# A change to a kernel

A Trainium2 kernel in Tile. Each change is traced through the code before it is run; then its result is given, and at the end why.

## The inputs

From the reference program:

~~~python
D_MODEL = 1024
BATCH = 1
SEQ = 512
DEPTH = 2
MLA_HEADS = 8
QK_NOPE_DIM = 64
QK_ROPE_DIM = 32
QK_HEAD_DIM = QK_NOPE_DIM + QK_ROPE_DIM
V_HEAD_DIM = 64
Q_LORA_RANK = 384
KV_LORA_RANK = 256
ROPE_THETA = 10000.0
Q_BLOCK = 128
RWKV_HEAD_DIM = 64
RWKV_HEADS = 4
RWKV_WIDTH = RWKV_HEADS * RWKV_HEAD_DIM
DECAY_LORA = 64
AAA_LORA = 64
GATE_LORA = 128
MV_LORA = 32
GN_EPS = 64e-5
CONV_WIDTH = 256
CONV_K = 3
D_FF = 4 * D_MODEL
N_BRANCH = 3
NORM_EPS = 1e-6
GATE_COLS = N_BRANCH * D_MODEL
MLA_COLS = Q_LORA_RANK + KV_LORA_RANK + QK_ROPE_DIM
RWKV_COLS = 3 * RWKV_WIDTH + DECAY_LORA + AAA_LORA + GATE_LORA
CONV_COLS = 3 * CONV_WIDTH
IN_COLS = GATE_COLS + MLA_COLS + RWKV_COLS + CONV_COLS
kernel_name = 'hybrid_mla_rwkv7_shortconv_block'
~~~

The reference program's inputs, by name, type and shape:

~~~text
x: float32 [1, 512, 1024]
positions: int32 [1, 512]
attn_norm: float32 [2, 1024]
w_in: float32 [2, 1024, 5536]
mla_q_a_norm: float32 [2, 384]
mla_wq_b: float32 [2, 384, 768]
mla_kv_a_norm: float32 [2, 256]
mla_wkv_b: float32 [2, 256, 1024]
mla_q_norm: float32 [2, 96]
mla_k_norm: float32 [2, 96]
mla_w_o: float32 [2, 512, 1024]
rwkv_mu: float32 [2, 1024]
rwkv_w0: float32 [2, 256]
rwkv_w2: float32 [2, 64, 256]
rwkv_a0: float32 [2, 256]
rwkv_a2: float32 [2, 64, 256]
rwkv_g2: float32 [2, 128, 256]
rwkv_k_k: float32 [2, 256]
rwkv_k_a: float32 [2, 256]
rwkv_r_k: float32 [2, 4, 64]
rwkv_ln_w: float32 [2, 256]
rwkv_ln_b: float32 [2, 256]
rwkv_w_o: float32 [2, 256, 1024]
rwkv_v1: float32 [1, 1024, 32]
rwkv_v_mu: float32 [1, 32]
rwkv_v0: float32 [1, 256]
rwkv_v2: float32 [1, 32, 256]
conv_w: float32 [2, 3, 256]
conv_w_o: float32 [2, 256, 1024]
w_out: float32 [2, 1024, 1024]
mlp_norm: float32 [2, 1024]
w_up: float32 [2, 1024, 4096]
w_down: float32 [2, 4096, 1024]
~~~

## The kernel

This version passes the check below. Parts that the changes do not touch are left out, as marked.

~~~python
import math
import numpy as np
import concourse.bass as bass
from concourse import mybir
F32 = mybir.dt.float32
F32R = mybir.dt.float32r
BF16 = mybir.dt.bfloat16
I32 = mybir.dt.int32
AF = mybir.ActivationFunctionType
ALU = mybir.AluOpType
AX = mybir.AxisListType
PSUM = bass.MemoryType.PSUM
P = 128
T = 512
D = 1024
NL = 2
NB = T // P
KD = D // P
DFF = 4096
RW = 256
C = 64
EPS = 1e-6
GN_EPS = 64e-5
HD = 96
SM_SCALE = HD ** -0.5
DECAY_C = math.exp(-0.5)
FC = {"ss": 9, "pk": 16, "am": (50, 40), "tri0": 6, "tri1": 10, "join0": 22, "join1": 9, "join2": 8, "in1": 9, "py": 2,
      "pS": 6, "pc": 9, "pr": 3, "pg": 6, "end": 8, "k0": 8, "kT": 6, "q0": 38, "q1": 38, "qT": 10,
      "att": [8, 6, 4, 3]}
WARM = 9
RW_ORDER = [6, 2, 0, 4, 3, 1, 5, 7]
WW = 512
def _cols(w):
    k, n = w.shape
    return w.reshape(k // P, P, n).transpose(1, 0, 2).reshape(P, -1)
def _blocks(inp, l):
# ... lines 37 to 44 left out
    first.append(w_in[:, r0 + RW_ORDER[3] * P:r0 + (RW_ORDER[3] + 1) * P])
    for k in range(KD):
        out.append(np.concatenate([f[k * P:(k + 1) * P] for f in first], axis=1))
    out.append(_cols(ex))
# ... lines 49 to 70 left out
    for q in range(4):
# ... lines 72 to 74 left out
        for m in range(8):
            out.append(_cols(inp["w_down"][l][q * 1024:(q + 1) * 1024, m * P:(m + 1) * P]))
    halves = []
    for b in out:
        halves += [b] if b.shape[1] <= WW else [b[:, i:i + WW] for i in range(0, b.shape[1], WW)]
    return halves
PC = {}
_n = 0
# ... lines 83 to 87 left out
NPC = _n
def _params(inp, l):
    a = np.zeros((P, NPC), np.float32)
    def put(name, v):
        v = v.reshape(-1, P).T
        a[:, PC[name]:PC[name] + v.shape[1]] = v
# ... lines 94 to 107 left out
def _small(inp, l):
    a = np.zeros((P, 3 * RW), np.float32)
    a[0:64, 0:RW] = inp["rwkv_w2"][l]
    a[64:128, 0:RW] = inp["rwkv_a2"][l]
    a[:, RW:2 * RW] = inp["rwkv_g2"][l]
    if l > 0:
        a[32:64, 2 * RW:3 * RW] = inp["rwkv_v2"][l - 1]
    return a
def pack(inp):
    inp = {k: np.asarray(v) for k, v in inp.items()}
    sizes, parts = [], []
    for l in range(NL):
        for b in _blocks(inp, l):
            sizes.append(b.shape[1])
            parts.append(np.ascontiguousarray(b).reshape(-1))
    return {
        "w": np.concatenate(parts),
        "wkv": np.ascontiguousarray(inp["mla_wkv_b"].reshape(NL, 2, P, 2, 512).transpose(0, 3, 1, 2, 4)),
        "wq": np.ascontiguousarray(inp["mla_wq_b"].reshape(NL, 3, P, 2, 384).transpose(0, 3, 1, 2, 4)),
# ... lines 127 to 133 left out
def trunk(tc, w, wkv, wq, xin, pos, pp, sm, rg, out, sizes):
    nc = tc.nc
    mm = nc.tensor.matmul
    from contextlib import ExitStack, nullcontext
    es = ExitStack()
    const = es.enter_context(tc.tile_pool(name="const", bufs=1))
    sbl = es.enter_context(tc.tile_pool(name="sbl", bufs=1))
    sb = es.enter_context(tc.tile_pool(name="sb", bufs=1))
    tiny = es.enter_context(tc.tile_pool(name="tiny", bufs=4))
    ps = es.enter_context(tc.tile_pool(name="ps", bufs=1, space=PSUM))
    dram = es.enter_context(tc.tile_pool(name="dram", bufs=1, space=bass.MemoryType.DRAM))
    BUFS = {"xg": 16, "mix": 8, "prep": 10, "am": 1, "ar": 4, "inv": 9, "tok": 2, "raw": 4, "hl": 4, "z": 2,
            "mg": 11, "col": 7, "kql": 4, "g": 2, "a": 2, "b": 2, "c": 2}
    cnt = [0]
    def tl(tag, shape=(P, T), dt=F32, bufs=None):
        cnt[0] += 1
        pool = sbl if tag in ("hi", "lo", "xg", "prep", "mix", "ar", "mg") else sb
        return pool.tile(list(shape), dt, tag=tag, name=f"{tag}_{cnt[0]}", bufs=bufs or BUFS[tag])
    def pt(tag, shape=(P, T)):
        cnt[0] += 1
        return ps.tile(list(shape), F32, tag="ps_" + tag, name=f"p{tag}_{cnt[0]}", bufs=BUFS[tag])
    def tn(n, dt=F32, tag="t16"):
        cnt[0] += 1
        return tiny.tile([P, n], dt, tag=tag, name=f"{tag}_{cnt[0]}", bufs=14)
    V, A, G = nc.vector, nc.scalar, nc.gpsimd
    ident = const.tile([P, P], F32, name="ident")
# ... lines 160 to 162 left out
    ones = const.tile([P, 2], F32, name="ones")
    V.memset(ones, 1.0)
    mhalf = const.tile([P, 1], F32, name="mhalf")
    V.memset(mhalf, -0.5)
    warm = const.tile([P, 2], F32, name="warm")
    A.activation(out=warm, in_=ones, func=AF.Exp)
    ppt = [const.tile([P, NPC], F32, name=f"pp{l}") for l in range(NL)]
# ... lines 170 to 172 left out
        mm(pwarm, ident, ident, start=True, stop=True)
# ... lines 174 to 176 left out
    def chain(mms):
        for i, (dst, a, b) in enumerate(mms):
            ins = mm(dst, a, b, start=(i == 0), stop=(i == len(mms) - 1))
            if i:
                tc.keep_in_program_order(ins)
    def weights():
        return ahead.pop(0) if ahead else load_weights()
    def load_weights(pieces=1):
# ... lines 185 to 190 left out
        for q in range(pieces):
            c = slice(q * n // pieces, (q + 1) * n // pieces)
            nc.sync.dma_start(out=raw[:, c], in_=w[off:off + n * P].rearrange("(p n) -> p n", p=P)[:, c])
            A.copy(hi[:, c], raw[:, c])
            V.tensor_tensor(out=lo[:, c], in0=raw[:, c], in1=hi[:, c], op=ALU.subtract)
        return hi, lo
    def weights_by(gains):
        i, off = wpos
        wpos[0], wpos[1] = i + 1, off + WW * P
        raw = tl("raw", (P, WW))
        nc.sync.dma_start(out=raw, in_=w[off:off + WW * P].rearrange("(p n) -> p n", p=P))
        wx = tl("inv").rearrange("p (k n) -> p k n", n=C)
        V.tensor_tensor(out=wx, in0=raw.rearrange("p (k n) -> p k n", n=C), in1=gains.unsqueeze(2).to_broadcast([P, KD, C]),
                        op=ALU.mult)
        return wx
    def load_kq(src):
        n = src.shape[1]
        raw = tl("raw", (P, WW))[:, 0:n]
        nc.sync.dma_start(out=raw, in_=src)
        hi = tl("prep", (P, T), F32R)[:, 0:n]
        lo = tl("kql", (P, 520), F32R)[:, 0:n]
        A.copy(hi, raw)
        V.tensor_tensor(out=lo, in0=raw, in1=hi, op=ALU.subtract)
        return hi, lo
    def gemm_steps(dst, wb, acts, off=0, step=P):
        n = len(acts)
        for k, (ah, al) in enumerate(acts):
            if wb is None:
                if k % 4 == 0:
                    hi, lo = weights()
                c0 = (k % 4) * P
            else:
                hi, lo = wb
                c0 = off + k * step
            mm(dst, hi[:, c0:c0 + P], ah, start=(k == 0), stop=False)
            yield
            mm(dst, hi[:, c0:c0 + P], al, start=False, stop=False)
            yield
            mm(dst, lo[:, c0:c0 + P], ah, start=False, stop=(k == n - 1))
            yield
    def run(steps, between=None):
        for i, _ in enumerate(steps):
            if between is not None and i % 2:
                next(between, None)
    def gemm(*args):
        run(gemm_steps(*args))
    last_split = []
    def split(tag, src, scale=None, tag_lo=None):
        hi = tl(tag, (P, T), F32R)
        lo = tl(tag_lo or tag, (P, T), F32R)
        if scale is None:
            A.copy(hi, src)
            V.tensor_tensor(out=lo, in0=src, in1=hi, op=ALU.subtract)
        else:
            last_split[:] = [
                A.activation(out=hi, in_=src, func=AF.Copy, scale=scale),
                V.scalar_tensor_tensor(out=lo, in0=src, scalar=scale, in1=hi, op0=ALU.mult, op1=ALU.subtract)]
        return hi, lo
    def places(m, tag):
        if tag is None:
            return tuple(tl("mix" if m < 4 else "prep", (P, T), F32R) for _ in range(2))
        if m < 4:
            both = tl("ar", (P, 2, T), F32R)
            return both[:, 0], both[:, 1]
        return tuple(tl(tag, (P, T), F32R) for _ in range(2))
    def split_into(hl, src):
        A.copy(hl[0], src)
        V.tensor_tensor(out=hl[1], in0=src, in1=hl[0], op=ALU.subtract)
    def rsqrt(v, n):
        y = tn(n)
        G.tensor_tensor(out=y, in0=v, in1=mhalf.to_broadcast([P, n]), op=ALU.pow)
        return y
    def token_ssq_steps(p4, acc):
        for b in range(NB):
            mm(p4[:, b:b + 1], acc[:, b * P:(b + 1) * P], ones[:, 0:1], start=(b == 0), stop=(b == NB - 1))
        yield
    def mean_rsqrt(p4, n, width):
        v = tn(width)
        V.tensor_scalar(out=v, in0=p4, scalar1=1.0 / n, scalar2=EPS, op0=ALU.mult, op1=ALU.add)
        return rsqrt(v, width)
    def spread(rs, dst, pst):
        pb = pt(pst)
        for b in range(NB):
            e = tl("tok", (P, 4, C)).rearrange("p a b -> p (a b)")[:, 0:P]
            V.tensor_copy(e, rs[:, b:b + 1].to_broadcast([P, P]))
            nc.tensor.transpose(pb[:, b * P:(b + 1) * P], e, ident)
        A.copy(dst, pb)
    def norm_in(xt, gcol):
        return [split("xg", xt[:, k], gcol[:, k:k + 1]) for k in range(KD)]
    def norm_scale(xt, squared, behind=None):
        acc = None
        for k in range(KD):
            s = tl("inv")
            with tc.issue_after(behind.ins) if behind else nullcontext():
                A.activation(out=s, in_=xt[:, k], func=AF.Square)
            if acc is None:
                acc = s
            else:
                n_ = tl("inv")
                V.tensor_tensor(out=n_, in0=acc, in1=s, op=ALU.add)
                acc = n_
        dst = tl("rstd", bufs=1)
        spread_at = []
        def steps():
            p4 = pt("c", (P, NB))
            for _ in token_ssq_steps(p4, acc):
                yield
            rs = mean_rsqrt(p4, D, NB)
            if squared:
                r2 = tn(NB)
                V.tensor_tensor(out=r2, in0=rs, in1=rs, op=ALU.mult)
                rs = r2
            spread_at.append(lambda: spread(rs, dst, "c"))
        return dst, steps(), lambda: spread_at[0]()
    xd = dram.tile([P, KD * T], F32, name="x_spill")
    zd = [dram.tile([P, KD * T], F32, name=f"z_spill{l}") for l in range(NL)]
    vd = dram.tile([P, 2 * T], F32, name="v_spill")
    xsrc = xin
    xt = tl("am", (P, KD, T))
    for k in range(KD):
        nc.sync.dma_start(out=xt[:, k], in_=xin[:, k * T:(k + 1) * T])
        if k < 4:
            ahead.append(load_weights(2 if k < 2 else 1))
    xg0 = norm_in(xt, ppt[0][:, PC["attn"]:PC["attn"] + 8])
    identb = const.tile([P, P], BF16, name="identb")
    V.tensor_copy(identb, ident)
    headsel = const.tile([P, 2], F32, name="headsel")
    V.memset(headsel, 0.0)
    V.memset(headsel[0:64, 0:1], 1.0)
    V.memset(headsel[64:128, 1:2], 1.0)
    bones = const.tile([P, P], F32, name="bones")
    V.memset(bones, 0.0)
    V.memset(bones[0:64, 0:64], 1.0)
    V.memset(bones[64:128, 64:128], 1.0)
    tmpa = sb.tile([P, T], F32, tag="inv", name="tmpa", bufs=BUFS["inv"])
    tmpb = sb.tile([P, T], F32, tag="inv", name="tmpb", bufs=BUFS["inv"])
    amask = const.tile([P, 2, 2, C], BF16, name="amask")
    for k_, op_ in enumerate((ALU.is_gt, ALU.is_ge)):
        m_ = tmpa[:, k_ * P:(k_ + 1) * P]
        V.tensor_copy(m_, bones)
        G.affine_select(out=m_, in_=m_, compare_op=op_, fill=0.0, base=0, pattern=[[1, P]], channel_multiplier=-1)
        for p_ in range(2):
            V.tensor_tensor(out=amask[:, p_, (p_ + k_ + 1) % 2], in0=m_[:, 0:C], in1=m_[:, C:P], op=ALU.add)
    x0 = const.tile([P, 16, 32], BF16, name="x0")
    id32 = tmpa[:, 0:32]
    V.tensor_reduce(out=id32, in_=ident.rearrange("p (q c) -> p c q", q=4), axis=AX.X, op=ALU.add)
    V.tensor_copy(tmpb.rearrange("p (j u) -> p j u", u=16), id32.unsqueeze(2).to_broadcast([P, 32, 16]))
    V.transpose(tmpa, tmpb)
    V.tensor_copy(x0.rearrange("p a b -> p (a b)"), tmpa)
    smask = const.tile([P, T], BF16, name="smask")
    V.memset(smask, 1.0)
    V.memset(smask.rearrange("p (c t) -> p c t", t=C)[:, :, 0:1], 0.0)
    cmask = const.tile([P, P], BF16, name="cmask")
    V.memset(cmask, 0.0)
    G.affine_select(out=cmask, in_=cmask, compare_op=ALU.is_ge, fill=-1e30, base=0,
                    pattern=[[-1, P]], channel_multiplier=1)
    pos_i = const.tile([P, NB], I32, name="pos_i")
    nc.sync.dma_start(out=pos_i, in_=pos)
    pos_f = const.tile([P, NB], F32, name="pos_f")
    V.tensor_copy(pos_f, pos_i)
    freq = const.tile([P, 16], F32, name="freq")
    fr = np.float32(10000.0) ** (-(np.arange(16, dtype=np.float32) * np.float32(2.0) / np.float32(32)))
    for i in range(16):
        G.memset(freq[:, i:i + 1], float(fr[i]))
    NR = NB * 16
    ang = tl("z")[:, 0:NB * 16].rearrange("p (a b) -> p a b", b=16)
    V.tensor_tensor(out=ang, in0=pos_f.unsqueeze(2).to_broadcast([P, NB, 16]),
                    in1=freq.unsqueeze(1).to_broadcast([P, NB, 16]), op=ALU.mult)
    af = ang.rearrange("p a b -> p (a b)")
    def rounded(dst, src):
        ti = tl("prep", (P, T), I32)[:, 0:NR]
        V.tensor_copy(ti, src)
        V.tensor_copy(dst, ti)
    two_pi = 2.0 * math.pi
    parts, rest = [], two_pi
    for _ in range(4):
        e = math.floor(math.log2(rest)) - 11
        c_ = math.floor(rest / 2.0 ** e) * 2.0 ** e
        parts.append(c_)
        rest -= c_
    nh, nl, ta, r_ = (tl("prep")[:, 0:NR] for i in range(4))
    V.tensor_scalar(out=ta, in0=af, scalar1=1.0 / (two_pi * 4096), scalar2=None, op0=ALU.mult)
    rounded(nh, ta)
    V.tensor_scalar(out=nh, in0=nh, scalar1=4096.0, scalar2=None, op0=ALU.mult)
    V.scalar_tensor_tensor(out=ta, in0=nh, scalar=-parts[0], in1=af, op0=ALU.mult, op1=ALU.add)
    V.scalar_tensor_tensor(out=ta, in0=nh, scalar=-parts[1], in1=ta, op0=ALU.mult, op1=ALU.add)
    V.tensor_scalar(out=ta, in0=ta, scalar1=1.0 / two_pi, scalar2=None, op0=ALU.mult)
    rounded(nl, ta)
    cur = af
    for c_ in parts:
        for n_ in (nh, nl):
            V.scalar_tensor_tensor(out=r_, in0=n_, scalar=-c_, in1=cur, op0=ALU.mult, op1=ALU.add)
            cur = r_
    V.tensor_scalar(out=ta, in0=r_, scalar1=math.pi, scalar2=-two_pi, op0=ALU.is_gt, op1=ALU.mult)
    V.tensor_tensor(out=r_, in0=r_, in1=ta, op=ALU.add)
    V.tensor_scalar(out=ta, in0=r_, scalar1=-math.pi, scalar2=two_pi, op0=ALU.is_lt, op1=ALU.mult)
    V.tensor_tensor(out=r_, in0=r_, in1=ta, op=ALU.add)
    V.tensor_scalar(out=r_, in0=r_, scalar1=3.1415925, scalar2=-3.1415925, op0=ALU.min, op1=ALU.max)
    cos = const.tile([P, NB, 16], F32, name="cos")
    sin = const.tile([P, NB, 16], F32, name="sin")
    halfpi = const.tile([P, 1], F32, name="halfpi")
    V.memset(halfpi, math.pi / 2)
    V.tensor_scalar(out=ta, in0=r_, scalar1=-1.0, scalar2=None, op0=ALU.mult)
    V.tensor_tensor(out=ta, in0=ta, in1=r_, op=ALU.max)
    A.activation(out=sin.rearrange("p a b -> p (a b)"), in_=r_, func=AF.Sin)
    A.activation(out=cos.rearrange("p a b -> p (a b)"), in_=ta, func=AF.Sin, scale=-1.0, bias=halfpi)
    rgt = []
    drv = []
    for l in range(NL):
        a = ppt[l]
        if l:
            nc.sync.dma_start(out=a, in_=pp[l])
        c_ = const.tile([P, 64], F32, name=f"rg{l}")
        nc.sync.dma_start(out=c_, in_=rg[l, 0].partition_broadcast(P))
        rgt.append(c_)
        d_ = const.tile([P, 13], F32, name=f"drv{l}")
        for k_, n_ in enumerate(("w0", "a0", "v0", "k_a")):
            V.tensor_scalar(out=d_[:, 2 * k_:2 * k_ + 2], in0=a[:, PC[n_]:PC[n_] + 2], scalar1=0.5,
                            scalar2=None, op0=ALU.mult)
        V.tensor_scalar(out=d_[:, 8:10], in0=d_[:, 6:8], scalar1=-1.0, scalar2=1.0,
                        op0=ALU.mult, op1=ALU.add)
        V.tensor_scalar(out=d_[:, 11:13], in0=a[:, PC["k_k"]:PC["k_k"] + 2], scalar1=-1.0, scalar2=None, op0=ALU.mult)
        V.memset(d_[:, 10:11], 1.0)
        V.scalar_tensor_tensor(out=d_[0:64, 10:11], in0=a[0:64, PC["qn"]:PC["qn"] + 1], scalar=SM_SCALE,
                               in1=a[0:64, PC["kn"]:PC["kn"] + 1], op0=ALU.mult, op1=ALU.mult)
        V.tensor_scalar(out=c_[:, 0:32], in0=c_[:, 0:32], scalar1=SM_SCALE, scalar2=None, op0=ALU.mult)
        drv.append(d_)
    es.enter_context(tc.manual_schedule(engines={mybir.EngineType.PE}))
    for l in range(NL):
        pr, dv, rgl = ppt[l], drv[l], rgt[l]
        def pcol(name, k=0, n=1):
            return pr[:, PC[name] + k:PC[name] + k + n]
        xg = norm_in(xt, pr[:, PC["attn"]:PC["attn"] + 8]) if l else xg0
        rstd, normed_steps, normed_spread = norm_scale(xt, False, None if l else last_split[0])
        mixed = {}
        def shifted(c, mu, dst):
            p0, p1 = dst.start_partition(), dst.start_partition() + dst.shape[0]
            G.tensor_tensor(out=dst, in0=c[p0:p1, 0:T], in1=c[p0:p1, 1:T + 1], op=ALU.subtract)
            V.scalar_tensor_tensor(out=dst, in0=dst, scalar=mu, in1=c[p0:p1, 1:T + 1],
                                   op0=ALU.mult, op1=ALU.add)
        def rwkv_gemm(pst="g", between=None):
            pg = pt(pst)
            run(gemm_steps(pg, None, xg), between)
            return pg
        def rwkv_cols(t, pg):
            c = tl("col", (P, T + 1))
            V.memset(c[:, 0:1], 0.0)
            with tc.high_priority():
                V.tensor_tensor(out=c[:, 1:T + 1], in0=pg, in1=rstd, op=ALU.mult)
            m_ = tl("mix")
            shifted(c, pcol("mu", t), m_)
            mixed[t] = m_
        pgs = [pt(pst) for pst in ("g", "g", "a", "b")]
        for k, (ah, al) in enumerate(xg):
            hi, lo = weights()
            for t, pg in enumerate(pgs):
                c = slice(t * P, (t + 1) * P)
                mm(pg, hi[:, c], ah, start=(k == 0), stop=False)
                mm(pg, hi[:, c], al, start=False, stop=False)
                mm(pg, lo[:, c], ah, start=False, stop=(k == KD - 1))
        for _ in normed_steps:
            pass
        sl = tl("sm", (P, 3 * RW), bufs=1)
        nc.sync.dma_start(out=sl, in_=sm[l])
        halves = (slice(0, C), slice(C, P))
        wx = weights_by(pr[:, PC["attn"]:PC["attn"] + 8])
        pe = pt("a")
        for k in range(KD):
            i = k % 2
            mm(pe[halves[i]], wx[:, k], xt[:, k], start=(k < 2), stop=(k >= KD - 2))
        pgs.append(pt("b"))
        for i, _ in enumerate(gemm_steps(pgs[4], None, xg)):
            if i == 8:
                normed_spread()
        for t in RW_ORDER[:3]:
            rwkv_cols(t, pgs.pop(0))
        odd = tl("inv")
        A.copy(odd[0:64], pe[64:128])
        ext = tl("ext", (P, T + 1), bufs=1)
        V.memset(ext[0:64, 0:1], 0.0)
        V.tensor_tensor(out=ext[0:64, 1:T + 1], in0=pe[0:64], in1=odd[0:64], op=ALU.add)
        V.tensor_tensor(out=ext[0:64, 1:T + 1], in0=ext[0:64, 1:T + 1], in1=rstd[0:64], op=ALU.mult)
        rwkv_cols(RW_ORDER[3], pgs[0])
        rwkv_cols(RW_ORDER[4], pgs[1])
        for t in RW_ORDER[5:]:
            rwkv_cols(t, rwkv_gemm())
        craw, mg, oc = [], [], []
        ob = []
        def evacuated(pg, c):
            with tc.high_priority():
                V.tensor_tensor(out=c, in0=pg, in1=rstd, op=ALU.mult)
            return c
        def gate_steps(z):
            pz = pt("g")
            yield from gemm_steps(pz, None, xg)
            with tc.high_priority():
                V.tensor_tensor(out=z, in0=pz, in1=rstd, op=ALU.mult)
                A.activation(out=z, in_=z, func=AF.Tanh, scale=0.5)
        def branch_steps(z, wb, acts, off, step, dst):
            po = pt("g")
            yield from gemm_steps(po, wb, acts, off, step)
            with tc.high_priority():
                V.scalar_tensor_tensor(out=dst, in0=z, scalar=1.0, in1=po, op0=ALU.add, op1=ALU.mult)
        def independent():
            for t in range(5):
                pg = pt("g")
                yield from gemm_steps(pg, None, xg)
                craw.append(evacuated(pg, tl("col", (P, T + 1))[:, 0:T]))
            for j in range(2):
                cols = []
                for _ in range(3):
                    pg = pt("g")
                    yield from gemm_steps(pg, None, xg)
                    cols.append(evacuated(pg, tl("mg")))
                    if len(cols) == 2:
                        u = tl("kql", (P, 520))[:, 0:T + 2]
                        G.memset(u[:, 0:2], 0.0)
                        G.tensor_tensor(out=u[:, 2:T + 2], in0=cols[0], in1=cols[1], op=ALU.mult)
                y_ = tl("mg")
                V.tensor_scalar(out=y_, in0=u[:, 0:T], scalar1=pcol("conv", j), scalar2=None, op0=ALU.mult)
                V.scalar_tensor_tensor(out=y_, in0=u[:, 1:T + 1], scalar=pcol("conv", 2 + j), in1=y_, op0=ALU.mult, op1=ALU.add)
                V.scalar_tensor_tensor(out=y_, in0=u[:, 2:T + 2], scalar=pcol("conv", 4 + j), in1=y_, op0=ALU.mult, op1=ALU.add)
                G.tensor_tensor(out=y_, in0=y_, in1=cols[2], op=ALU.mult)
                hi = tl("mg", (P, T), F32R)
                lo = tl("mg", (P, T), F32R)
                A.copy(hi, y_)
                G.tensor_tensor(out=lo, in0=y_, in1=hi, op=ALU.subtract)
                oc.append((hi, lo))
            for m in range(8):
                z = tl("z")
                yield from gate_steps(z)
                nc.sync.dma_start(out=zd[l][:, m * T:(m + 1) * T], in_=z)
            for m in range(8):
                if m % 2 == 0:
                    wb = weights()
                z = tl("z")
                yield from gate_steps(z)
                mg.append(tl("mg"))
                yield from branch_steps(z, wb, oc, (m % 2) * P, 256, mg[m])
            for m in range(8):
                if m % 2 == 0:
                    wb = weights()
                z = tl("z")
                yield from gate_steps(z)
                yield from branch_steps(z, wb, ob, (m % 2) * P, 256, z)
                G.tensor_tensor(out=mg[m], in0=mg[m], in1=z, op=ALU.add)
        others = independent()
        def fill(n):
            for _ in range(n):
                next(others, None)
        TW = tl("prep")
        xwa = mixed[6]
        A.activation(out=TW[0:64], in_=xwa[0:64], func=AF.Tanh)
        rt = [mixed[0], mixed[1]]
        kt = [mixed[2], mixed[3]]
        vt = [mixed[4], mixed[5]]
        if l > 0:
            xv = tl("prep")
            shifted(ext, pr[32:64, PC["v_mu"]:PC["v_mu"] + 1], xv[32:64])
        AR, BK, bon = [], [], []
        eC = const.tile([P, 2, 8], F32, name=f"eC{l}")
        def bct(t_):
            return t_.rearrange("p (b c t) -> p b c t", b=NB, t=C)
        pss = pt("c", (P, NB, 2, 2))
        sqs = []
        for j in range(2):
            sq = tl("inv")
            A.activation(out=sq, in_=kt[j], func=AF.Square, scale=pcol("k_k", j))
            sqs.append(sq)
        fill(FC["ss"])
        for j, sq in enumerate(sqs):
            for b in range(NB):
                mm(pss[:, b, j, :], sq[:, b * P:(b + 1) * P], headsel, start=True, stop=True)
        vss = tn(16)
        V.tensor_scalar(out=vss, in0=pss.rearrange("p a b c -> p (a b c)"), scalar1=1e-24, scalar2=None, op0=ALU.max)
        rs16v = rsqrt(vss, 16).rearrange("p (b j h) -> p b j h", b=NB, j=2)
        lws, as_ = [], []
        for j in range(2):
            pw, pa = pt("a"), pt("b")
            mm(pw, sl[0:64, j * P:(j + 1) * P], TW[0:64], start=True, stop=True)
            mm(pa, sl[64:128, j * P:(j + 1) * P], xwa[64:128], start=True, stop=True)
            lw = tl("prep")
            A.activation(out=lw, in_=pw, func=AF.Tanh, scale=0.5, bias=dv[:, j:j + 1])
            a_ = tl("prep")
            A.activation(out=a_, in_=pa, func=AF.Tanh, scale=0.5, bias=dv[:, 2 + j:3 + j])
            lws.append(lw)
            as_.append(a_)
        vg = []
        if l > 0:
            for j in range(2):
                pv = pt("a")
                mm(pv, sl[32:64, 2 * RW + j * P:2 * RW + (j + 1) * P], xv[32:64], start=True, stop=True)
                s_ = tl("prep")
                A.activation(out=s_, in_=pv, func=AF.Tanh, scale=0.5, bias=dv[:, 4 + j:5 + j])
                vg.append(s_)
        AM = tl("am", (P, 4, NB, 2, P))
        for j in range(2):
            lw, a_ = lws[j], as_[j]
            V.tensor_scalar(out=lw, in0=lw, scalar1=-DECAY_C / 2, scalar2=-DECAY_C / 2, op0=ALU.mult, op1=ALU.add)
            W_ = tl("prep")
            V.tensor_tensor_scan(out=W_, data0=smask, data1=lw, initial=0.0, op0=ALU.mult, op1=ALU.add)
            k2 = tl("prep")
            A.activation(out=k2, in_=a_, func=AF.Identity, scale=dv[:, 6 + j:7 + j], bias=dv[:, 8 + j:9 + j])
            V.tensor_tensor(out=k2, in0=k2, in1=kt[j], op=ALU.mult)
            A.activation(out=a_, in_=a_, func=AF.Copy, scale=-0.5, bias=-0.5)
            eW = tl("kql", (P, 520)).rearrange("p (c t) -> p c t", t=C + 1)
            V.memset(eW[:, :, 0:1], 1.0)
            A.activation(out=eW[:, :, 1:C + 1], in_=W_.rearrange("p (c t) -> p c t", t=C), func=AF.Exp)
            eN = W_
            A.activation(out=eN, in_=W_, func=AF.Exp, scale=-1.0)
            A.copy(eC[:, j, :], eW[:, :, C])
            ex = tl("prep").rearrange("p (b h c) -> p b h c", b=NB, h=2)
            A.copy(ex, rs16v[:, :, j, :].unsqueeze(3).to_broadcast([P, NB, 2, C]))
            fill(FC["pk"])
            pk = pt("c")
            for b in range(NB):
                nc.tensor.transpose(pk[:, b * P:(b + 1) * P], ex[:, b].rearrange("p h c -> p (h c)"), ident)
            kk = tl("prep")
            V.scalar_tensor_tensor(out=kk, in0=kt[j], scalar=dv[:, 11 + j:12 + j], in1=pk, op0=ALU.mult, op1=ALU.mult)
            ar = tl("ar", (P, NB, 4, C))
            bk = tl("ar", (P, NB, 4, C))
            with tc.high_priority():
                V.tensor_tensor(out=ar[:, :, 1:3], in0=bct(kk), in1=eW[:, :, 0:C].rearrange("p (b c) t -> p b c t", b=NB),
                                op=ALU.mult)
                V.tensor_tensor(out=ar[:, :, 0:4:3], in0=bct(rt[j]),
                                in1=eW[:, :, 1:C + 1].rearrange("p (b c) t -> p b c t", b=NB), op=ALU.mult)
                V.tensor_tensor(out=kk, in0=kk, in1=a_, op=ALU.mult)
                V.tensor_tensor(out=bk[:, :, 1:3], in0=bct(kk), in1=bct(eN), op=ALU.mult)
                V.tensor_tensor(out=bk[:, :, 0:4:3], in0=bct(k2), in1=bct(eN), op=ALU.mult)
            AR.append(ar)
            BK.append(bk)
            fill(FC["am"][j])
            for bb in range(2):
                pqs = [pt("ab"[hp], (P, 2, 2, P)) for hp in range(2)]
                for b2 in range(2):
                    for p in range(2):
                        b = 2 * bb + b2
                        for hp in range(2):
                            hs = slice(hp * C, hp * C + C)
                            mm(pqs[hp][:, b2, p], bk[hs, b, 2 * p:2 * p + 2].rearrange("k s t -> k (s t)"),
                               ar[hs, b, 2 * p:2 * p + 2].rearrange("k s t -> k (s t)"), start=True, stop=True)
                for hp in range(2):
                    V.tensor_tensor(out=AM[:, 2 * j + hp, 2 * bb:2 * bb + 2], in0=pqs[hp],
                                    in1=amask.rearrange("p a b c -> p a (b c)").unsqueeze(1).to_broadcast([P, 2, 2, P]),
                                    op=ALU.mult)
            if l > 0:
                s_ = vg[j]
                vf = tl("prep")
                nc.sync.dma_start(out=vf, in_=vd[:, j * T:(j + 1) * T])
                V.tensor_scalar(out=s_, in0=s_, scalar1=0.5, scalar2=0.5, op0=ALU.mult, op1=ALU.add)
                V.tensor_tensor(out=vf, in0=vf, in1=vt[j], op=ALU.subtract)
                V.tensor_tensor(out=vf, in0=vf, in1=s_, op=ALU.mult)
                V.tensor_tensor(out=vt[j], in0=vt[j], in1=vf, op=ALU.add)
            else:
                nc.sync.dma_start(out=vd[:, j * T:(j + 1) * T], in_=vt[j])
            V.scalar_tensor_tensor(out=k2, in0=rt[j], scalar=pcol("r_k", j), in1=k2, op0=ALU.mult, op1=ALU.mult)
            pb = pt("c")
            mm(pb, bones, k2, start=True, stop=True)
            bo = tl("mix")
            V.tensor_tensor(out=bo, in0=pb, in1=vt[j], op=ALU.mult)
            bon.append(bo)
        AMu = AM.rearrange("p h b c t -> p (h b) c t")
        At = []
        for s_ in range(2):
            dg = tl("inv")
            d4 = dg.rearrange("p (t d u) -> p d u t", t=16, d=2)
            for q in range(4):
                qs, c2 = slice(32 * q, 32 * q + 32), q // 2
                c0 = c2 * C + (q % 2) * 32 + s_ * 16
                (V.tensor_copy if q % 2 else A.copy)(
                    d4[qs], AMu[qs, :, 1 - c2, c0:c0 + 16].unsqueeze(1).to_broadcast([32, 2, 16, 16]))
            at = tl("inv")
            V.transpose(at, dg)
            V.memset(at[:, s_ * 16:s_ * 16 + 15 * 33 + 1:33], 1.0)
            At.append(at.rearrange("p (t i) -> p t i", i=32))
        Xs = tl("inv", (P, 16, 32))
        V.tensor_copy(Xs, x0)
        while len(craw) < 5:
            fill(1)
        sums = []
        for t0, t1 in ((0, 2), (2, 5)):
            acc = None
            for t in range(t0, t1):
                s = tl("inv")
                A.activation(out=s, in_=craw[t], func=AF.Square)
                if acc is not None:
# ... lines 677 to 679 left out
        for t in range(1, 32):
# ... lines 681 to 686 left out
            if t == 16:
                for i, acc in enumerate(sums):
                    sums[i] = pt("c", (P, NB))
                    for _ in token_ssq_steps(sums[i], acc):
                        pass
        xj = tl("inv")
        V.transpose(xj, Xs.rearrange("p a b -> p (a b)"))
        Xh = tl("inv", (P, 16, 32))
        A.copy(Xh, xj.rearrange("p (j u) -> p u j", u=16))
        Zf = [tl("prep").rearrange("p (u t) -> p u t", t=C) for _ in range(2)]
        for j in range(2):
# ... lines 698 to 712 left out
        for c2, up_ in enumerate(ups):
            (V.tensor_copy if c2 else A.copy)(T1[up_], pT1[c2][up_])
        fill(FC["join1"])
        pZ = [pt("ab"[c2], (P, 16, 32)) for c2 in range(2)]
# ... lines 717 to 720 left out
        for j in range(2):
            for c2, lo_ in enumerate(los):
                (V.tensor_copy if c2 else A.copy)(Zf[j][lo_, :, 32:64], pZ[c2][lo_, 8 * j:8 * j + 8])
        fill(FC["join2"])
        hss = [slice(h * C, (h + 1) * C) for h in range(4)]
        jss = [slice(j * P, (j + 1) * P) for j in range(2)]
        halves = (slice(0, C), slice(C, P))
        yt = [tl("mix") for _ in range(2)]
        def chunk_inputs(b):
            bkts = []
            for p in range(2):
# ... lines 732 to 734 left out
                bkt = tl("bkt", (P, RW), bufs=3)
                A.copy(bkt, pq)
                bkts.append(bkt)
            pv = pt("c", (P, RW))
# ... lines 739 to 741 left out
            for p in range(2):
                A.copy(uvs[p][halves[p]], pv[halves[p]])
            yield
            prs = [pt("b", (P, RW)) for _ in range(2)]
            for h, hs in enumerate(hss):
                for p in range(2):
                    mm(prs[p][halves[1 - p], hs], AM[halves[p], h, b, p, halves[1 - p]], uvs[p][halves[p], hs],
                       start=True, stop=True)
            for p in range(2):
                rv = tl("rv", (P, RW), bufs=2)
                A.copy(rv[halves[1 - p]], prs[p][halves[1 - p]])
                ready.append((bkts[p], uvs[p], rv))
            yield
        def chunk_outputs(c, uv, R_, yb):
            p, b = c % 2, c // 2
            yr = halves[p]
            py = pt("c", (P, RW))
            for h, hs in enumerate(hss):
                mm(py[yr, hs], AM[:, h, b, p, yr], uv[:, hs], start=True, stop=True)
            yf = yb.rearrange("p h c -> p (h c)")
            if c:
                V.tensor_tensor(out=yf[yr], in0=py[yr], in1=R_[yr], op=ALU.add)
            else:
                A.copy(yf[yr], py[yr])
        def group_norm(yb):
            mn = tn(4)
            V.tensor_reduce(out=mn, in_=yb, axis=AX.X, op=ALU.add)
            V.tensor_scalar(out=mn, in0=mn, scalar1=-1.0 / C, scalar2=None, op0=ALU.mult)
            V.tensor_tensor(out=yb, in0=yb, in1=mn.unsqueeze(2).to_broadcast([P, 4, C]), op=ALU.add)
            sq = tl("tok", (P, 4, C))
            A.activation(out=sq, in_=yb, func=AF.Square)
            vr = tn(4)
            V.tensor_reduce(out=vr, in_=sq, axis=AX.X, op=ALU.add)
            V.tensor_scalar(out=vr, in0=vr, scalar1=1.0 / C, scalar2=GN_EPS, op0=ALU.mult, op1=ALU.add)
            rs = rsqrt(vr, 4)
            V.tensor_tensor(out=yb, in0=yb, in1=rs.unsqueeze(2).to_broadcast([P, 4, C]), op=ALU.mult)
        def feature_major(b, yb):
            pq = pt("c", (P, 2, P))
            for j in range(2):
                nc.tensor.transpose(pq[:, j], yb[:, 2 * j:2 * j + 2].rearrange("p h c -> p (h c)"), ident)
            for j in range(2):
                V.tensor_scalar(out=yt[j][:, b * P:(b + 1) * P], in0=pq[:, j],
                                scalar1=pcol("ln_w", j), scalar2=pcol("ln_b", j), op0=ALU.mult, op1=ALU.add)
        codes = []
        def code_split(t):
            gcol = pcol("kva", t) if t < 2 else pcol("qa", t - 2)
            hi = tl("prep", (P, T), F32R)
            A.activation(out=hi, in_=craw[t], func=AF.Copy, scale=gcol)
            lo = tl("col", (P, T + 1), F32R)[:, 0:T]
            V.scalar_tensor_tensor(out=lo, in0=craw[t], scalar=gcol, in1=hi, op0=ALU.mult, op1=ALU.subtract)
            codes.append((hi, lo))
# ... lines 793 to 798 left out
        for c in range(8):
            b, p = c // 2, c % 2
            rr, yr = halves[1 - p], halves[p]
            bkt, uv, rv = ready.pop(0)
            if c:
# ... lines 804 to 806 left out
                R_ = tl("rr", (P, RW), bufs=2)
                V.tensor_tensor(out=R_[rr], in0=pc[rr], in1=rv[rr], op=ALU.add)
                A.copy(R_[yr], pc[yr])
                fill(FC["py"])
                chunk_outputs(*last)
# ... lines 812 to 814 left out
            else:
                R_ = rv
# ... lines 817 to 844 left out
            S = Sn
# ... lines 846 to 852 left out
        def rope(dst, src, c3, s3, n):
            t1 = tl("ta", (P, 4, 16), bufs=2)
            t2 = tl("ta", (P, 4, 16), bufs=2)
            x1, x2 = src[:, :, 0:16], src[:, :, 16:32]
            V.tensor_tensor(out=t1[:, 0:n], in0=x1, in1=c3, op=ALU.mult)
            G.tensor_tensor(out=t2[:, 0:n], in0=x2, in1=s3, op=ALU.mult)
            V.tensor_tensor(out=dst[:, :, 0:16], in0=t1[:, 0:n], in1=t2[:, 0:n], op=ALU.subtract)
            t1 = tl("ta", (P, 4, 16), bufs=2)
            t2 = tl("ta", (P, 4, 16), bufs=2)
            V.tensor_tensor(out=t1[:, 0:n], in0=x1, in1=s3, op=ALU.mult)
            G.tensor_tensor(out=t2[:, 0:n], in0=x2, in1=c3, op=ALU.mult)
            V.tensor_tensor(out=dst[:, :, 16:32], in0=t1[:, 0:n], in1=t2[:, 0:n], op=ALU.add)
        def shared_key():
            pq = pt("c", (P, NB, 32))
            for b in range(NB):
                nc.tensor.transpose(pq[:, b], ext[0:32, 1 + b * P:1 + (b + 1) * P], ident[0:32, 0:32])
            kpe = tl("tok", (P, 4, C))[:, :, 0:32]
            V.tensor_copy(kpe, pq)
# ... lines 871 to 880 left out
        def heads_ssq(src, w, ss):
            for h in range(4):
                jk = tl("tok", (P, 4, C))
                A.activation(out=jk.rearrange("p h c -> p (h c)")[:, 0:w], in_=src[:, h, 0:w], func=AF.Square,
                             accum_out=ss[:, h:h + 1])
        def k_products(hf):
# ... lines 887 to 889 left out
            for b in range(NB):
# ... lines 891 to 899 left out
                A.activation(out=Vm[hf][b // 2][:, b % 2], in_=pk4[:, :, C:2 * C], func=AF.Copy, scale=rs_kv[:, b:b + 1])
                kf = tl("inv")[:, 0:4 * HD].rearrange("p (h c) -> p h c", c=HD)
                V.tensor_scalar(out=kf[:, :, 0:C], in0=pk4[:, :, 0:C], scalar1=rs_kv[:, b:b + 1], scalar2=None, op0=ALU.mult)
                heads_ssq(kf, C, ss[:, 4 * b:4 * b + 4])
# ... lines 904 to 907 left out
        def k_finish(hf, kfs, rk):
            kT.append([tl("ar", (P, 2, T)) for _ in range(2)] if hf == 0 else [kq1[:, 0:2], kq1[:, 2:4]])
            for b in range(NB):
# ... lines 911 to 919 left out
                for i in range(2):
                    A.copy(kT[hf][i][0:HD, :, blk], pq[0:HD, 2 * i:2 * i + 2])
        def q_products(hf):
            wqs = [load_kq(wq[l, hf, kc]) for kc in range(3)]
            ss, qfs = tn(16), []
            for b in range(NB):
                blk = slice(b * P, (b + 1) * P)
                pk = pt("ab"[b % 2], (P, 384))
                for kc in range(3):
# ... lines 929 to 932 left out
                    mm(pk, cl[:, blk], whi, start=False, stop=(kc == 2))
                qf = tl("inv")[:, 0:4 * HD].rearrange("p (h c) -> p h c", c=HD)
                V.tensor_scalar(out=qf.rearrange("p h c -> p (h c)"), in0=pk, scalar1=rs_q[:, b:b + 1], scalar2=None, op0=ALU.mult)
                heads_ssq(qf, HD, ss[:, 4 * b:4 * b + 4])
# ... lines 937 to 963 left out
        A.activation(out=sg, in_=mixed[7], func=AF.Tanh, scale=0.5)
        V.tensor_scalar(out=sg, in0=sg, scalar1=0.5, scalar2=0.5, op0=ALU.mult, op1=ALU.add)
# ... lines 966 to 970 left out
        for j in range(2):
# ... lines 972 to 975 left out
            hi = tl("mix", (P, T), F32R)
            A.copy(hi, yt[j])
            lo = tl("col", (P, T + 1), F32R)[:, 0:T] if j else tl("mix", (P, T), F32R)
            V.tensor_tensor(out=lo, in0=yt[j], in1=hi, op=ALU.subtract)
# ... lines 980 to 988 left out
        def scores(hf, b, h):
# ... lines 990 to 996 left out
            V.tensor_reduce(out=nm[:, h:h + 1], in_=psc[:, 0:n], axis=AX.X, op=ALU.max, negate=True)
            pe = tl("inv")
            A.activation(out=pe[:, 0:n], in_=psc[:, 0:n], func=AF.Exp, bias=nm[:, h:h + 1], accum_out=rsum[:, h:h + 1])
            rec = tn(1)
            V.reciprocal(rec, rsum[:, h:h + 1])
            V.tensor_scalar(out=pe[:, 0:n], in0=pe[:, 0:n], scalar1=rec, scalar2=None, op0=ALU.mult)
            return pe
        def transposed(pe, b, h):
            n = (b + 1) * P
            pq = pt("b")
            for kb in range(b + 1):
                nc.tensor.transpose(pq[:, kb * P:(kb + 1) * P], pe[:, kb * P:(kb + 1) * P], ident)
            pT = tl("inv")
            (V.tensor_copy if h % 2 else A.copy)(pT[:, 0:n], pq[:, 0:n])
            return pT
        def values(hf, b, pT):
            blk = slice(b * P, (b + 1) * P)
            po = pt("c", (P, 2, P))
            for f in range(2):
                for kb in range(b + 1):
                    for i in range(2):
                        mm(po[halves[i], f], Vm[hf][kb // 2][:, kb % 2, 2 * f + i], pT[2 * f + i][:, kb * P:(kb + 1) * P],
                           start=(kb == 0), stop=(kb == b))
            for f in range(2):
                hi, lo = oa[2 * hf + f]
                A.copy(hi[:, blk], po[:, f])
                V.tensor_tensor(out=lo[:, blk], in0=po[:, f], in1=hi[:, blk], op=ALU.subtract)
        units = [(hf, b, h) for hf in range(2) for b in range(NB) for h in range(4)]
# ... lines 1025 to 1038 left out
        for m in range(8):
            wb = weights()
            z = tl("inv")
            nc.sync.dma_start(out=z, in_=zd[l][:, m * T:(m + 1) * T])
            run(branch_steps(z, wb, oa, 0, P, z))
            merged.append(places(m, "mix"))
            with tc.high_priority() if m > 5 else nullcontext():
                (V if m > 5 else G).tensor_tensor(out=mg[m], in0=mg[m], in1=z, op=ALU.add)
                split_into(merged[m], mg[m])
        xt = tl("am", (P, KD, T))
        for i in range(2):
            nc.sync.dma_start(out=xt[:, 4 * i:4 * i + 4].rearrange("p a t -> p (a t)"),
                              in_=xsrc[:, i * 4 * T:(i + 1) * 4 * T])
        for m in range(8):
            pg = pt("g")
            gemm(pg, None, merged)
            xm = xt[:, m]
            V.scalar_tensor_tensor(out=xm, in0=pg, scalar=0.5, in1=xm, op0=ALU.mult, op1=ALU.add)
        h2 = norm_in(xt, pr[:, PC["mlp"]:PC["mlp"] + 8])
        rstd2, h2_steps, h2_spread = norm_scale(xt, True)
        ptags = ["g", "a", "b", "c"]
        pi = 0
        for q in range(4):
            us = []
            for m in range(8):
# ... lines 1064 to 1066 left out
                if (q, m) == (0, 2):
                    h2_spread()
                rl = tl("inv")
                A.activation(out=rl, in_=pu, func=AF.Relu)
                V.tensor_tensor(out=rl, in0=pu, in1=rl, op=ALU.mult)
                us.append(places(m, "mg") if q % 2 else places(m, None))
                split_into(us[m], rl)
            for m in range(8):
                pd = pt(ptags[pi % 4])
                pi += 1
                gemm(pd, None, us)
                d_ = tl("inv")
                V.tensor_tensor(out=d_, in0=pd, in1=rstd2, op=ALU.mult)
                xm = xt[:, m]
                V.tensor_tensor(out=xm, in0=xm, in1=d_, op=ALU.add)
                if q == 3:
# ... lines 1083 to 1086 left out
def kernel(**inputs):
# ... lines 1088 to 1093 left out
    for name, a in packed.items():
        arrays[f"in_{name}_dram"] = a
        args.append(nc.dram_tensor(f"in_{name}_dram", a.shape, mybir.dt.from_np(a.dtype), kind="ExternalInput").ap())
    args.append(nc.dram_tensor("out_0_dram", (P, KD * T), F32, kind="ExternalOutput").ap())
# ... lines 1098 to 1100 left out
    got = np.asarray(r.results[0]["out_0_dram"])
    return np.ascontiguousarray(got.reshape(P, KD, T).transpose(2, 1, 0).reshape(1, T, D))
~~~

## The check

Each version is built for the chip and then run in the instruction-level simulator with its race detector on. The run must end, and the outputs must be finite and agree with the reference within bounds. A version can fail by a data race, a semaphore race, a deadlock, NaN or inf, wrong values, a read of memory that it has not written, or a refusal by the build. The simulator fills memory that was never written with NaN and refuses most reads of bytes that still belong to an earlier tile. Tile gives a tile its slot at its first write; tiles of one tag take their slots in the order in which the code first writes them, while other ready work may be reordered; a deadlock over slots is found when the kernel is built.

## Change 1, to the kernel above

~~~diff
--- before.py
+++ after.py
@@ -455,20 +455,23 @@
         halves = (slice(0, C), slice(C, P))
         wx = weights_by(pr[:, PC["attn"]:PC["attn"] + 8])
         pe = pt("a")
+        parts = 2 if l else 4
+        w_ = P // parts
         for k in range(KD):
-            i = k % 2
-            mm(pe[halves[i]], wx[:, k], xt[:, k], start=(k < 2), stop=(k >= KD - 2))
+            i = k % parts
+            mm(pe[i * w_:(i + 1) * w_], wx[:, k, 0:w_], xt[:, k], start=(k < parts), stop=(k >= KD - parts))
         pgs.append(pt("b"))
         for i, _ in enumerate(gemm_steps(pgs[4], None, xg)):
             if i == 8:
                 normed_spread()
         for t in RW_ORDER[:3]:
             rwkv_cols(t, pgs.pop(0))
-        odd = tl("inv")
-        A.copy(odd[0:64], pe[64:128])
         ext = tl("ext", (P, T + 1), bufs=1)
         V.memset(ext[0:64, 0:1], 0.0)
-        V.tensor_tensor(out=ext[0:64, 1:T + 1], in0=pe[0:64], in1=odd[0:64], op=ALU.add)
+        for i in range(1, parts):
+            odd = tl("inv")
+            A.copy(odd[0:w_], pe[i * w_:(i + 1) * w_])
+            V.tensor_tensor(out=ext[0:w_, 1:T + 1], in0=ext[0:w_, 1:T + 1] if i > 1 else pe[0:w_], in1=odd[0:w_], op=ALU.add)
         V.tensor_tensor(out=ext[0:64, 1:T + 1], in0=ext[0:64, 1:T + 1], in1=rstd[0:64], op=ALU.mult)
         rwkv_cols(RW_ORDER[3], pgs[0])
         rwkv_cols(RW_ORDER[4], pgs[1])
~~~

### Trace

1. The hunk, in order.
 - New names: `parts` (4 at l = 0, 2 at l = 1) and `w_` (32, then 64).
 - The eight `pe` matmuls write `pe[i * w_:(i + 1) * w_]` in one bank of tag "a", from `wx[:, k, 0:w_]`, with start and stop tests on `parts`.
 - The single `odd` copy and 64-row add go. A loop over i in 1..parts-1 takes one "inv" tile per trip, copies a `pe` slice to it and adds it into `ext[0:w_, 1:T + 1]`.
 - `tl("ext")` and its column memset now come before the copies.
 - The multiply of `ext[0:64, 1:T + 1]` by `rstd[0:64]` is unchanged context.

2. Names. `parts` was the list of two-pi pieces, last used at `for c_ in parts` before the layer loop, and no printed line of the layer body reads it. `w_` is distinct from `W_`, `w` and `wb`. `halves` stays defined for `chunk_inputs` and is assigned again later. No printed reader is disturbed.

3. Matmul groups at l = 0. For k = 0, i = 0: rows 0:32, start true, stop (0 >= 4) false. For k = 3: rows 96:128, start true. For k = 4: rows 0:32, start false, stop true. For k = 7: rows 96:128, stop true. Each quadrant gets exactly two matmuls, k and k+4. Does one group's start wipe another's written bits? The Trainium skill (PSUM) states that the clear covers the bank times only the quadrants written; M = 32 is one quadrant each, so the four groups are independent.

4. Legality of the tiles. Stationary operand `wx[:, k, 0:32]` is [128, 32], moving `xt[:, k]` is [128, 512], output 32 rows by 512 fp32 = 2 KiB, one bank. Is a start at partition 96 allowed? The Trainium skill (TensorE, tile position) lists 0/32/64/96 for the column tile. All four use all 128 rows, so these are different column tiles of one row group, which may share a bank. What an unseen builder check adds is not shown.

5. Arithmetic of rows 0:32 at l = 0. Quadrant i holds the sum over k = i and k = i+4. Trip i = 1: `odd` = quadrant 1, ext = `pe[0:32]` + odd, covering k 0, 4, 1, 5. Trip 2: in0 is `ext[0:32, 1:T + 1]`, adds 2 and 6. Trip 3 adds 3 and 7. All eight are present. ScalarE may read PSUM at 32, 64 and 96 and write SBUF at 0; VectorE has at most one PSUM input, and its SBUF operands start at partition 0. These rows come out right.

6. At l = 1, parts = 2 and w_ = 64: i = k % 2, rows 0:64 and 64:128, start k < 2, stop k >= 6. The loop runs once, with in0 = `pe[0:64]` and odd = `pe[64:128]`. That is the old computation, with `ext` declared and its column memset moved ahead of the copy.

7. Slots. Tag "inv" has 9 buffers. At l = 0 three `odd` tiles replace one. Could a slot wait on something later? Each `odd` has one reader, the add right after it. Tiles before it are the squares and partial sums, whose final reader is in `token_ssq_steps`, already issued in `for _ in normed_steps`, and `wx`, read by the `pe` matmuls. None needs a later instruction of this loop. `pe`'s last reader is the third copy, and what it reads comes only from finished matmuls. The next "a" tile can wait on it without a cycle. Reads and writes of each tile are ordered by Tile. No deadlock and no race show.

8. Who writes each byte of `ext` that the unchanged multiply reads? The line is `V.tensor_tensor(out=ext[0:64, 1:T + 1], in0=ext[0:64, 1:T + 1], in1=rstd[0:64], op=ALU.mult)`. It reads rows 0..63, columns 1..512.
 - The memset `V.memset(ext[0:64, 0:1], 0.0)` writes column 0 only.
 - The loop at l = 0 writes `ext[0:w_, 1:T + 1]` with w_ = 32: rows 0..31.
 - The old add wrote `ext[0:64, 1:T + 1]`, so rows 32..63 had values, and that writer was removed for l = 0.
 So rows 32..63, columns 1..512 have no writer under this tile at l = 0.

9. Could an earlier tile have written those bytes? `ext` is tag "ext" with bufs=1 in pool `sb`, and l = 0 is its first tile. The slot has therefore never been written as `ext` before. The bytes are either NaN fill or, if the space had another owner, another tile's bytes. Both are reads the check refuses.

10. Does the content matter downstream at l = 0? `shared_key` transposes `ext[0:32, ...]` in its printed line, and `shifted(ext, ...)` is under `if l > 0`. At l = 1 the new `ext` has all 64 rows written. So the bad rows would not reach the printed output path; a check on outputs alone would not see it. The read itself is nevertheless an executed VectorE operand of 32 x 512 unwritten elements, and its product would be NaN on the way.

11. Weighing. The matmul grouping, partial sums, slots and layer 1 hold. One fault is certain on every schedule: at layer 0 the multiply by `rstd[0:64]` covers 64 rows while the new loop fills 32. It is met at that instruction, before any output. The forecast is a refusal for reading never-written memory, with NaN on the way as the nearby name for the same event. The smaller chance of passing rests on the rows being dead and the simulator tolerating the read.

Verdict before the run: it reads memory that it has not written, or goes out of bounds (chance of passing: 6 in 100).

### Result

The version read memory that it had not written, or went out of bounds.

~~~text
RuntimeError: Attempt to read data for sbuf tensor ext_95_538 (id: 116) accessed memory that's partially uninitialized
~~~

## Trying a fix

Step 8 of the trace found this fault. The message's sbuf tensor `ext_95_538` is the layer 0 tile of tag "ext", partially uninitialized because `w_` is 32 while the multiply reads 64 rows. The repair has to bound that multiply, `rstd` included, by `0:w_`, which keeps the four-way split.

~~~diff
--- before.py
+++ after.py
@@ -473,5 +473,5 @@
             A.copy(odd[0:w_], pe[i * w_:(i + 1) * w_])
             V.tensor_tensor(out=ext[0:w_, 1:T + 1], in0=ext[0:w_, 1:T + 1] if i > 1 else pe[0:w_], in1=odd[0:w_], op=ALU.add)
-        V.tensor_tensor(out=ext[0:64, 1:T + 1], in0=ext[0:64, 1:T + 1], in1=rstd[0:64], op=ALU.mult)
+        V.tensor_tensor(out=ext[0:w_, 1:T + 1], in0=ext[0:w_, 1:T + 1], in1=rstd[0:w_], op=ALU.mult)
         rwkv_cols(RW_ORDER[3], pgs[0])
         rwkv_cols(RW_ORDER[4], pgs[1])
~~~

At layer 0 the multiply now reads rows 0..31, all written by the loop; at layer 1 `w_` is 64 and the line is as before. The printed reader at layer 0, `shared_key`, takes `ext[0:32, ...]`, and `shifted(ext, ...)` runs only at layer 1. No tile or instruction is added. The remaining risk is the order of the four column-tile matmuls or a left-out reader of `ext`, both of which look unlikely to fail. Chance of passing: 90 in 100.

The patched version passed the check.

The pass confirms that the `0:w_` multiply cures the bad read while the four-way split stays, and that build and simulator accept the 32-row outputs and three `odd` tiles; the patched version was not run on a chip. It adds no order and gives up nothing of the change. The bound is not the only repair, though the try says that it "has to" be: a write of rows 32..63 before the multiply would also give every byte that it reads a writer. The memset of `ext[0:64, 0:1]` still writes 64 rows, which is harmless. The forecast spoke of "a left-out reader of `ext`"; none made the check fail.

## Why change 1 failed

The rule, that an operand must have been written, comes from the check's text and the message. Before the change the 64-row add wrote everything that the multiply reads; the column memset never covered columns 1..512.

Only the checker objects: on a chip the old multiply would scale stale bytes, lane by lane, into rows that the printed code does not use at layer 0 (not run).

The trace in hindsight. Step 8 decided it, and step 9 adds that this is the first `ext` tile. One false detail, in step 7: "the squares and partial sums, whose final reader is in `token_ssq_steps`". Of the 8 squares and 7 sums, only the last sum is read there; the others are last read by the adds in `norm_scale`. Those are issued earlier too, so the slot conclusion stands. The same list omits `tmpa` and `tmpb`, also of tag "inv". The result settles the doubt in step 11 on tolerance of a dead-row read: it is refused. The patched version's pass settles, for build and simulator, the 32-row outputs of step 4 and the slots of step 7. Step 10 leans on `shared_key`, partly left out; the pass supports it.

To carry over. When a change narrows what is written to a tile, compare every later read of that tile with the bytes that still have a writer, an in-place operation's input included. The simulator refuses most such reads, this VectorE multiply's among them, even where the extra rows feed nothing.
